# A change to a kernel

A Trainium2 kernel in raw Bass. Each change is traced through the code before it is run; then its result is given, and at the end why.

## The inputs

From the reference program:

~~~python
D_MODEL = 1024
BATCH = 1
SEQ = 256
DEPTH = 2
N_BRANCH = 4
HEAD_DIM = 64
BRANCH_WIDTH = D_MODEL // N_BRANCH
N_HEADS = BRANCH_WIDTH // HEAD_DIM
NORM_EPS = 1e-6
RW_DECAY_LORA = 64
RW_AAA_LORA = 64
RW_GATE_LORA = 128
RW_DECAY_SCALE = 0.606531
RW_LN_EPS = 64e-5
SB_BLOCK = 128
RET_CHUNK = 128
RET_GN_EPS = 1e-5
ROPE_BASE = 10000.0
CONV_WIDTH = 31
CONV_LN_EPS = 1e-5
D_FF = 2816
N_EXPERTS = 8
TOP_K = 2
D_FF_EXPERT = 1408
MOE_BLOCK = 256
RW_IN = 3 * BRANCH_WIDTH + RW_DECAY_LORA + RW_AAA_LORA + RW_GATE_LORA
SB_IN = 3 * BRANCH_WIDTH
RET_IN = 4 * BRANCH_WIDTH
CONV_IN = 2 * BRANCH_WIDTH
N_IN = RW_IN + SB_IN + RET_IN + CONV_IN
MIX_SPLITS = [RW_IN, RW_IN + SB_IN, RW_IN + SB_IN + RET_IN]
RW_SPLITS = [BRANCH_WIDTH, 2 * BRANCH_WIDTH, 3 * BRANCH_WIDTH,
             3 * BRANCH_WIDTH + RW_DECAY_LORA, 3 * BRANCH_WIDTH + RW_DECAY_LORA + RW_AAA_LORA]
N_A_LAYERS = DEPTH // 2
N_B_LAYERS = DEPTH - N_A_LAYERS
LRU_WIDTH = D_MODEL
LRU_HEADS = 8
def setup_inputs(seed=0):
    out = dict(first_inputs(seed))
    for name, value in second_inputs(seed + 1).items():
        if name != "x":
            out[name + "_2"] = value
    return out
def setup_inputs(seed=0):
    import zlib
    import numpy as np
    out = dict(_drawn_inputs(seed))
    spreads = {}
    factors = {'rw_k_k': 3.069,
     'rw_ln_b': 8.0,
     'conv_b': 4.878,
     'conv_ln_b': 8.0,
     'a_norm_2': 5.052,
     'a_gate_b_2': 8.0,
     'kv_norm_2': 8.0,
     'k_norm_2': 8.0,
     'cmp_pos_2': 28.139,
     'cmp_b1_2': 51.428,
     'cmp_b2_2': 37.368,
     'b_norm_2': 8.0,
     'b_gate_b_2': 64.0,
     'q_norm_2': 8.0,
     'f_norm_2': 3.169}
    for name, (base, spread) in spreads.items():
        noise = np.random.default_rng([zlib.crc32(name.encode()), seed]).standard_normal(out[name].shape)
        drawn = base * np.exp(spread * noise) if base else spread * noise
        out[name] = __import__('jax').numpy.asarray(drawn.astype(out[name].dtype))
    for name, factor in factors.items():
        out[name] = (out[name] * factor).astype(out[name].dtype)
    return out
~~~

## The kernel

This version passes the check below. Parts that the changes do not touch are left out, as marked.

~~~python
from contextlib import ExitStack
import numpy as np
import concourse.bass as bass
from concourse import mybir
F32 = mybir.dt.float32
F32R = mybir.dt.float32r
I32 = mybir.dt.int32
U32 = mybir.dt.uint32
ALU = mybir.AluOpType
ACT = mybir.ActivationFunctionType
AX = mybir.AxisListType.X
P = 128
T = 256
TT = T // P
D = 1024
KT = D // P
HD = 64
NH = 4
NHQ = 16
G = 4
# ... lines 21 to 25 left out
LN_EPS = 1e-5
TAPS = 31
TAPS2 = 4
# ... lines 29 to 35 stand in the diff
HID = 256
NEG = -1e30
LEVELS = 7
# ... lines 39 to 43 left out
SLAB = 4096
RING = 3
IN_SLABS, OUT_SLABS = 6, 3
EXPERT_SLABS = IN_SLABS + OUT_SLABS
HALF_SLAB = SLAB // 2
OUT_UNIT = 2 * IN_SLABS
OUT_UNITS = 2 * OUT_SLABS
UNITS = [*range(FT), *range(OUT_UNIT, OUT_UNIT + OUT_UNITS)]
SPLIT_BUFS = 3
# ... lines 53 to 57 left out
    place, at = {}, 0
# ... lines 59 to 81 left out
        at, n = CONSTS[name]
# ... lines 83 to 130 left out
def parameter_array(a):
    c = np.zeros((P, N_PARAMS), np.float32)
    def put(name, v, rows=slice(0, P)):
        at, n = PARAMS[name]
# ... lines 135 to 161 left out
    w2 = a["cmp_w2_2"].reshape(2, 2, P, HD)
# ... lines 163 to 171 left out
def weight_stream(a):
    slabs = []
    def add(w):
        w = w.reshape(P, -1)
        slab = np.zeros((P, SLAB), np.float32)
        slab[:, :w.shape[1]] = w
        slabs.append(slab)
    def rows(w):
        return w.reshape(-1, P, w.shape[-1]).transpose(1, 0, 2)
    def wide(w):
        for n in range(0, w.shape[1], 512):
            cut = w[:, n:n + 512]
            if cut.shape[1] < 512:
                cut = np.concatenate([cut, np.zeros((cut.shape[0], 512 - cut.shape[1]), np.float32)], 1)
            add(rows(cut))
    def expert(w1, w3, w2):
        for f in range(0, FE, 2 * P):
            pad = np.zeros((D, max(0, f + 2 * P - FE)), np.float32)
            cut = rows(np.concatenate([w1[:, f:f + 2 * P], pad, w3[:, f:f + 2 * P], pad], 1))
# ... lines 191 to 196 stand in the diff
        order = [w[:, 0:rw], w[:, rw:rw + 512], w[:, sb:sb + 512],
                 w[:, rw + 512:sb], w[:, sb + 512:sb + 768], w[:, sb + 768:ret], w[:, ret:]]
        wide(np.concatenate(order, 1))
        for i in range(4):
            wide(a["w_gate"][l, i])
        for i in range(0, 4, 2):
            add(rows(np.concatenate([a["w_branch"][l, b] for b in BRANCH_ORDER[i:i + 2]])))
        wide(a["w_out"][l])
        if l == 0:
            for h in range(2):
                s = slice(h * FE, h * FE + FE)
# ... lines 208 to 214 stand in the diff
            w = a["f_w_in_2"][l]
            expert(w[:, :2 * FE][:, s], w[:, 2 * FE:][:, s], a["f_w_out_2"][l][s])
    wide(a["a_w_in_2"][0])
    add(a["a_gate_w_2"][0].transpose(2, 0, 1, 3))
# ... lines 219 to 231 left out
        self.sem, self.names, self.count = sem, names, 0
    def at(self, name, rnd=0):
        return rnd * len(self.names) + self.names.index(name) + 1
    def mark(self, ins, name, rnd=0):
# ... lines 236 to 241 left out
        self.eng, self.sem, self.count = eng, sem, 0
# ... lines 243 to 245 left out
    def run(self, ins, steps=None, name=None, rnd=0):
        if steps is None:
            self.count += 1
            ins.then_inc(self.sem, 1)
            self.eng.wait_ge(self.sem, self.count)
        else:
            self.eng.wait_ge(steps.sem, steps.mark(ins, name, rnd))
def build(nc, stream, consts_in, params_in, x_in, out):
    n_slabs = stream.shape[0]
    assert EXPERT_SLABS % RING == 0
    with ExitStack() as ctx:
        def sb(name, shape, dt=F32):
            return ctx.enter_context(nc.sbuf_tensor(name, shape, dt))
        def sem(name):
            return ctx.enter_context(nc.semaphore(name))
# ... lines 261 to 263 left out
        ring = sb("ring", [P, RING, SLAB])
        consts = sb("consts", [P, N_CONSTS])
        params = sb("params", [P, N_PARAMS])
        small = sb("small", [P, 256])
        router_gates = sb("router_gates", [P, TT, NE])
        crowded = sb("crowded", [P, 1], I32)
        top_index = sb("top_index", [P, TT, 8], U32)
        glu = sb("glu", [P, 2, T])
        with ExitStack() as shared:
            def split_operand(name, shape, dt=F32R):
                return shared.enter_context(nc.sbuf_tensor(name, shape, dt))
            w_hi = split_operand("w_hi", [P, SPLIT_BUFS, HALF_SLAB])
            w_lo = split_operand("w_lo", [P, SPLIT_BUFS, HALF_SLAB])
# ... lines 277 to 282 stand in the diff
            at, n = CONSTS[name]
            return consts[:, at:at + n]
        def par(name, i=0, n=1, rows=slice(0, P)):
            at, _ = PARAMS[name]
            return params[rows, at + i:at + i + n]
        def w(at, *dims, rows=slice(0, P)):
            n = 1
            for d in dims:
                n *= d
            ap = work[rows, at:at + n]
            return ap if len(dims) == 1 else ap.rearrange(
                "p (a b) -> p a b" if len(dims) == 2 else "p (a b c) -> p a b c", **dict(zip("abc", dims)))
        def bank(b, n=1, rows=slice(0, P)):
            return banks[rows, b:b + n, :].rearrange("p a b -> p (a b)")
        def grid(ap, a):
            return ap.rearrange("p (a b) -> p a b", a=a)
# ... lines 299 to 305 left out
        PT, VT, BR, SIG, MATS, INV, MX = 0, 5632, 6656, 8704, 16896, 20992, 25088
# ... lines 307 to 310 left out
        MERGED = SIG + 512 * 4 * BRANCH_ORDER[0]
        pT = w(PT, 22, T)
# ... lines 313 to 324 stand in the diff
        loaded = sem("loaded")
        landed = [sem(f"landed{i}") for i in range(RING)]
        slab_used = sem("slab_used")
# ... lines 328 to 353 left out
        glu_full, glu_silu, glu_done = sem("glu_full"), sem("glu_silu"), sem("glu_done")
        ffn_added = sem("ffn_added")
        input_half, input_hi, input_lo = sem("input_half"), sem("input_hi"), sem("input_lo")
        unit_hi, unit_lo = sem("unit_hi"), sem("unit_lo")
        hidden_hi, hidden_lo = sem("hidden_hi"), sem("hidden_lo")
# ... lines 359 to 367 stand in the diff
        lru_conv = sem("lru_conv")
        LR_V = Steps(sem("lru_vector"), "rate", "square0", "done0", "square1", "done1")
# ... lines 370 to 385 left out
        FIRST_EXPERT = {"dense": 0, "moe": 2, "f0": 2 + NE, "f1": 4 + NE}
        MIX, REC, ATT = 7 + 8 + 2 + 2, 4 + 1 + 2, 3 + 2 + 2 + 2
# ... lines 388 to 393 stand in the diff
        TASKS = [(g, a, b) for g in range(G) for a in range(TT) for b in range(2)]
        def at_s(k):
# ... lines 396 to 403 left out
        def wait_unit_free(eng, name, h, u):
            before, part = u - SPLIT_BUFS, 2 * SPLIT[name] + h
            if before >= OUT_UNIT:
                eng.wait_ge(out_used, part * OUT_UNITS + before - OUT_UNIT + 1)
            elif before >= 0:
                eng.wait_ge(glu_full, (FIRST_EXPERT[name] + h) * FT + min(before, FT - 1) + 1)
            elif part:
                eng.wait_ge(out_used, part * OUT_UNITS + before + 1)
# ... lines 412 to 417 left out
        def _(sp):
# ... lines 419 to 421 left out
            def load_slab(slot, n, cols=SLAB):
                sp.dma_start(ring[:, slot % RING, 0:cols], stream[n, :, 0:cols]).then_inc(landed[slot % RING], 16)
            def singles(first, last):
                for n in range(first, last):
                    if n >= RING:
                        sp.wait_ge(slab_used, n + 1 - RING)
                    load_slab(n, n)
            def parts(first, count):
                with sp.Fori(0, count) as e:
                    for j in range(EXPERT_SLABS):
                        sp.wait_ge(slab_used, e * EXPERT_SLABS + (first + j + 1 - RING))
# ... lines 433 to 443 left out
            sp.wait_ge(ffn_added, 4 * (FIRST_EXPERT["f1"] + 2) + 1)
# ... lines 445 to 447 left out
        def _(pool):
            def ffn_split(name):
                for h in range(2):
                    for t in range(FT):
                        pool.wait_ge(glu_done, (h + FIRST_EXPERT[name]) * FT + t + 2)
                        n = (h + 2 * SPLIT[name]) * FT + t + 1
                        pool.tensor_copy(g_hi[:, t, :], hidden[:, t, :]).then_inc(hidden_hi, 1)
# ... lines 455 to 460 stand in the diff
                RW_G.mark(pool.memset(w(MATS, 4096), 0.0), "zeroed", l)
                pool.wait_ge(RW_V.sem, RW_V.at("mats1", l))
                for n in range(LEVELS):
# ... lines 464 to 466 left out
                    mask = consts[:, at + n * P:at + n * P + P].unsqueeze(1).to_broadcast([P, 8, P])
                    RW_G.mark(pool.tensor_tensor(w(LEVEL_AT, 8, P), w(MATS, 8, P), mask, ALU.mult),
# ... lines 469 to 474 stand in the diff
        def _(act):
            chain = Chain(act, a_chain)
            run = chain.run
            def f(out_, in_, func, **kw):
                return act.activation(out_, in_, func, **kw)
            def norm(n):
# ... lines 481 to 488 left out
                for a in range(TT):
                    if n in (2, 4, 6):
                        after = FIRST_EXPERT[{2: "moe", 4: "f0", 6: "f1"}[n]]
                        act.wait_ge(ffn_added, 4 * after + 1 - 2 * (TT - 1 - a))
# ... lines 493 to 505 left out
            def win(l, halves):
                for q in halves:
                    act.wait_ge(win_full, 13 * l + q + 1)
                    src = banks[:, 6 + q % 2, :]
                    if q < 8:
                        dst = w(PT + 512 * q, 512)
                    elif q < 10:
                        dst = vt[:, q - 8, :]
                    else:
                        dst = w(PT + 512 * (q - 2), 512)
                    chain.to(f(dst, src, ACT.Copy), win_out, 13 * l + q + 1)
            def gate(l, n):
                act.wait_ge(gate_full, 16 * l + n + 1)
                f(w(SIG + 512 * n, 512), banks[:, 6 + n % 2, :], ACT.Sigmoid).then_inc(gate_out, 1)
# ... lines 520 to 602 left out
            def split_unit(name, h, u):
                first = FIRST_SLAB[name] + h * EXPERT_SLABS
                n = first + u // 2
                act.wait_ge(landed[n % RING], 16 * (n // RING + 1))
                wait_unit_free(act, name, h, u)
                f(w_hi[:, u % SPLIT_BUFS, 0:unit_cols(u)], unit_of_ring(u, first), ACT.Copy).then_inc(unit_hi, 1)
            def split_input(n, i):
# ... lines 610 to 613 left out
                f(h_hi[:, 4 * i:4 * i + 4, :], hT[:, 4 * i:4 * i + 4, :], ACT.Copy).then_inc(input_hi, 1)
            def ffn_split(name, n, gain):
# ... lines 616 to 619 left out
                for h in range(2):
                    for t in range(FT):
                        act.wait_ge(glu_full, (h + FIRST_EXPERT[name]) * FT + t + 1)
                        act.wait_ge(glu_done, (h + FIRST_EXPERT[name]) * FT + t)
                        f(glu[:, t % 2, :], banks[:, 4 + t % 4, 0:T], ACT.Silu).then_inc(glu_silu, 1)
# ... lines 625 to 630 left out
            def ffn(name):
                first = FIRST_EXPERT[name]
                with act.Fori(0, N_PARTS[name]) as e:
                    for t in range(FT):
# ... lines 635 to 652 stand in the diff
                for q in range(8):
                    act.wait_ge(ain_full, q + 1)
                    src = banks[:, 4 + q % 4, :]
                    if q < 4:
                        ins = f(w(512 * q, 512), src, ACT.Gelu_apprx_tanh)
                    else:
                        dst = w(2048, KT, T + 4)[:, 2 * (q - 4):2 * (q - 4) + 2, 3:3 + T]
# ... lines 660 to 662 left out
                for i in range(2):
                    heads = range(4 * i, 4 * i + 4)
                    for h in heads:
                        act.wait_ge(ag_full, h + 1)
                        src = banks[:, 4 + h % 4, :]
# ... lines 668 to 680 left out
            def keys_and_queries():
                for n in range(2):
                    act.wait_ge(kv_full, n + 1)
                    src = grid(banks[:, 4 + n, :], 2)
                    dst = w(KC + 1024 * n, G, T)
# ... lines 686 to 717 left out
            def hidden_layer(v):
                act.wait_ge(KV_P.sem, KV_P.at(f"hidden{v}"))
# ... lines 720 to 736 left out
            def at_copy(k):
# ... lines 738 to 744 left out
                f(at_t(k)[:, 0:n], bank(4, 2)[:, 0:n], ACT.Copy).then_inc(at_copied, 1)
            def at_store(u):
                g, a = u // TT, u % TT
                act.wait_ge(at_out, u + 1)
                f(w(22016, KT, T)[:, 2 * g:2 * g + 2, a * P:a * P + P], grid(bank(6)[:, 0:2 * P], 2),
                  ACT.Copy).then_inc(at_stored, 1)
# ... lines 751 to 772 left out
                    act.wait_ge(RT_V.sem, RT_V.at("flag"))
# ... lines 774 to 789 left out
        def _(pe):
# ... lines 791 to 797 left out
            def mm(out_, lhsT, rhs, start=True, stop=True, **kw):
                return pe.matmul(out_, lhsT, rhs, start=start, stop=stop, **kw)
            pending = []
            def used(full, value):
                pending.append((full, value))
            def release():
                while pending:
                    pe.wait_ge(*pending.pop())
                    pe.sem_inc(slab_used, 1)
# ... lines 807 to 983 left out
                    pe.wait_ge(RW_A.sem, RW_A.at("rows", l))
# ... lines 985 to 1051 left out
                        pe.wait_ge(RW_A.sem, RW_A.at("w1", l))
# ... lines 1053 to 1122 left out
            def slab_of_part(e, j):
                n = slab[0] + j
                pe.wait_ge(landed[n % RING], e * (16 * EXPERT_SLABS // RING) + 16 * (n // RING + 1))
                return ring[:, n % RING, :]
            def split_mm(out_, lhsT, rhs, start, stop):
                mm(out_, lhsT[0], rhs[0], start, False)
                mm(out_, lhsT[0], rhs[1], False, False)
                return mm(out_, lhsT[1], rhs[0], False, stop)
            def ffn_split(name):
                first, first_part = FIRST_EXPERT[name], 2 * SPLIT[name]
                pe.wait_ge(input_lo, 2 * SPLIT[name] + 2)
                with pe.Fori(0, 2) as e:
                    for t in range(FT):
                        if t >= 4:
                            pe.wait_ge(glu_done, (e + first) * FT + t - 2)
# ... lines 1138 to 1144 left out
                        ins.then_inc(glu_full, 1)
                    pe.wait_ge(ffn_added, (e + first) * 4 + 1)
# ... lines 1147 to 1160 left out
                pe.wait_ge(slab_used, slab[0])
            def ffn(name):
                first = FIRST_EXPERT[name]
                release()
                with pe.Fori(0, N_PARTS[name]) as e:
                    for j in range(IN_SLABS):
                        s = slab_of_part(e, j)
# ... lines 1168 to 1177 stand in the diff
                    pe.wait_ge(ffn_added, (e + first) * 4 + 1)
                    for k in range(FT):
                        if k % 4 == 0:
                            s = slab_of_part(e, IN_SLABS + k // 4)
                        pe.wait_ge(glu_done, (e + first) * FT + k + 2)
                        for b in range(4):
                            at = (k % 4) * D + (b % 2) * 512
                            ins = mm(banks[:, b, :], w(k * T + (b // 2) * P, P), s[:, at:at + 512],
                                     k == 0, k == FT - 1)
                        release()
# ... lines 1188 to 1251 stand in the diff
                    for q in range(2):
                        fill(s, q, ain_full, ain_out, 0, 2 * c + q, q == 1)
                release()
# ... lines 1255 to 1269 left out
            def hidden_layer(v):
# ... lines 1271 to 1279 left out
                used(KV_P.sem, KV_P.at(f"hidden{v}"))
            def query(q):
# ... lines 1282 to 1288 left out
                if q % 2:
                    used(Q_P.sem, Q_P.at(f"full{q}"))
# ... lines 1291 to 1300 left out
            def keys_and_queries():
                for c in range(2):
                    s = take()
                    for q in range(2):
                        two_tiles(s, q, banks[:, 4 + 2 * c + q, :]).then_inc(kv_full, 1)
# ... lines 1306 to 1308 left out
                for a in range(TT):
                    pe.wait_ge(kv_out, a + 1)
                    token_tile(s, a, banks[:, 4 + a, :], hT).then_inc(kv_full, 1)
# ... lines 1312 to 1436 left out
                    pe.wait_ge(RT_V.sem, RT_V.at("chosen"))
# ... lines 1438 to 1445 left out
                    pe.wait_ge(RT_V.sem, RT_V.at("flag"))
# ... lines 1447 to 1465 left out
        def _(dve):
            chain = Chain(dve, v_chain)
            run = chain.run
            tt, ts, stt = dve.tensor_tensor, dve.tensor_scalar, dve.scalar_tensor_tensor
            MUL, ADD, SUB, MAX = ALU.mult, ALU.add, ALU.subtract, ALU.max
# ... lines 1471 to 1489 left out
            def ffn_split(name):
# ... lines 1491 to 1493 left out
                for h in range(2):
# ... lines 1495 to 1506 left out
                    for b in range(4):
                        xs = x[:, b // 2, (b % 2) * 512:(b % 2) * 512 + 512]
# ... lines 1509 to 1596 left out
                            run(dve.tensor_copy(w(at, 8, P), bc(const("ident"), 8)))
# ... lines 1598 to 1755 left out
            def project(r):
                for c in range(2):
                    dve.wait_ge(proj_full, 2 * r + c + 1)
                    for a in range(TT):
                        xs = x[:, a, 512 * c:512 * c + 512]
# ... lines 1761 to 1765 left out
            def route():
# ... lines 1767 to 1775 left out
                run(tt(small[:, 6:8], top[:, :, 1], top[:, :, 0], SUB), RT_V, "gap")
                dve.wait_ge(RT_A.sem, RT_A.at("exp"))
# ... lines 1778 to 1784 stand in the diff
                           ALU.is_equal, MUL))
                    run(ts(tmp, const("experts"), idx[:, a, 1:2], small[:, 10 + a:11 + a], ALU.is_equal, MUL))
                    run(tt(router_gates[:, a, :], router_gates[:, a, :], tmp, ADD))
                    run(ts(tmp, const("experts"), idx[:, a, 0:1], None, ALU.is_equal))
                    ins = stt(chosen[:, a, 0:NE], const("experts"), idx[:, a, 1:2], tmp, ALU.is_equal, ADD)
                    if a:
                        run(ins, RT_V, "chosen")
                    else:
                        run(ins)
                run(dve.tensor_copy(gate_of[:, :, 0:NE], router_gates[:, :, :]))
                dve.wait_ge(RT_P.sem, RT_P.at("slots"))
# ... lines 1796 to 1840 stand in the diff
                    for t in range(FT):
                        dve.wait_ge(glu_silu, (e + first) * FT + t + 1)
                        tt(w(t * T, T), glu[:, t % 2, :], banks[:, 4 + t % 4, T:2 * T], MUL).then_inc(glu_done, 1)
                    dve.wait_ge(slab_used, e * EXPERT_SLABS + LAST_MOE_SLAB)
                    dve.wait_ge(ffn_added, (e + first) * 4 + 1)
                    for b in range(4):
                        xs = x[:, b // 2, (b % 2) * 512:(b % 2) * 512 + 512]
                        stt(xs, banks[:, b, :], gates_[:, b // 2, bass.ds(e, 1)], xs, MUL, ADD).then_inc(ffn_added, 1)
                dve.wait_ge(ffn_added, 4 * (first + N_PARTS[name]) + 1)
# ... lines 1850 to 1909 left out
            def keys_and_queries():
# ... lines 1911 to 1915 left out
                for v in range(2):
                    src = w(KC + 1024 * v, G, T).rearrange("p g (n s) -> p s g n", s=CS)
# ... lines 1918 to 1976 left out
            def cmp_mask():
                dve.wait_ge(CA_P.sem, CA_P.at("scores"))
                for r in range(2):
                    for a in range(TT):
                        src = grid(bank(4 + r)[:, 8 * a * NC:8 * (a + 1) * NC], 8)
# ... lines 1982 to 2048 left out
~~~

## The check

Each version is built for the chip and then run in the instruction-level simulator with its race detector on. The run must end, and the outputs must be finite and agree with the reference within bounds. A version can fail by a data race, a semaphore race, a deadlock, NaN or inf, wrong values, a read of memory that it has not written, or a refusal by the build. The simulator fills memory that was never written with NaN and refuses most reads of bytes that still belong to an earlier tile.

## Change 1, to the kernel above

~~~diff
--- before.py
+++ after.py
@@ -29,7 +29,7 @@
 NE = 8
 FE = 1408
 FT = FE // P
-CAP = 96
+CAP = 128
 LRU_C = 8.0
 CB, CS = 32, 16
 NC = (T - CB) // CS + 1
@@ -191,6 +191,11 @@
             add(cut.reshape(P, KT, 2, 2, P).transpose(0, 3, 1, 2, 4))
         for f in range(0, FE, 4 * P):
             add(rows(w2[f:f + 4 * P]))
+    def token_expert(w1, w3, w2):
+        for f in range(0, FE, 2 * P):
+            add(rows(np.concatenate([w1[:, f:f + 2 * P], w3[:, f:f + 2 * P]], 1)))
+        for f in range(0, FE, 4 * P):
+            add(rows(w2[f:f + 4 * P]))
     for l in range(2):
         w = a["w_in"][l]
         rw, sb, ret = 1024, 1792, 2816
@@ -208,7 +213,7 @@
                 expert(a["ffn_w1"][0][:, s], a["ffn_w3"][0][:, s], a["ffn_w2"][0][s])
         else:
             for e in range(NE):
-                expert(a["moe_w1"][0, e], a["moe_w3"][0, e], a["moe_w2"][0, e])
+                token_expert(a["moe_w1"][0, e], a["moe_w3"][0, e], a["moe_w2"][0, e])
     def ffn(l):
         for h in range(2):
             s = slice(h * FE, h * FE + FE)
@@ -277,6 +282,7 @@
             h_hi, h_lo = split_operand("h_hi", [P, KT, T]), split_operand("h_lo", [P, KT, T])
             g_hi, g_lo = split_operand("g_hi", [P, FT, T]), split_operand("g_lo", [P, FT, T])
             hidden = split_operand("hidden", [P, FT, T], F32)
+            sel_turned = split_operand("sel_turned", [P, 2, TT * P])
         work = sb("work", [P, 27136])
         banks = ctx.enter_context(nc.psum_tensor("banks", [P, 8, 512], F32))
         def const(name, *index):
@@ -313,12 +319,16 @@
         vt = w(VT, TT, 512)
         br = w(BR, KT, T)
         sig = w(SIG, 4 * KT, T)
-        sel = w(3072, TT, CAP)
-        sel_gate = w(3264, TT, CAP)
-        sel_turned = w(3456, TT * P, rows=slice(0, CAP))
-        gathered = w(3712, KT, CAP)
-        result = w(4480, D, rows=slice(0, CAP))
-        chosen, slot, gate_of = (w(5504 + 32 * i, TT, 16) for i in range(3))
+        flat_hidden = hidden[:, :, :].rearrange("p a b -> p (a b)")
+        gathered = grid(flat_hidden[:, 0:KT * CAP], KT)
+        sel = grid(flat_hidden[:, 1024:1024 + TT * CAP], TT)
+        token_hidden = grid(flat_hidden[:, 1280:1280 + 4 * P], 2)
+        input_parts = (h_hi[:, 0:4, :].rearrange("p a (b s) -> p (a b) s", b=2),
+                       h_lo[:, 0:4, :].rearrange("p a (b s) -> p (a b) s", b=2))
+        result_parts = (h_hi[:, 4:8, :].rearrange("p a b -> p (a b)"), h_lo[:, 4:8, :].rearrange("p a b -> p (a b)"))
+        hidden_parts = (g_hi[:, :, :].rearrange("p a (b s) -> p (a b) s", b=2),
+                        g_lo[:, :, :].rearrange("p a (b s) -> p (a b) s", b=2))
+        chosen, slot, gate_of = (w(26112 + 32 * i, TT, 16) for i in range(3))
         KC, EXW, HIDN, KR, KD, VSW, QR, GA, KCM, VCM = 0, 2048, 3968, 4224, 6272, 8320, 9344, 11392, 11520, 11584
         HB, KSQ, QSQ = 12288, 14336, 16896
         Q_BANK = (6, 7, 4, 5)
@@ -359,9 +369,15 @@
         out_used = sem("out_used")
         RT_P = Steps(sem("router_products"), "logits", "slots")
         RT_V = Steps(sem("router_vector"), "gap", "chosen", "flag")
-        sp_selected, sp_inputs, sp_gathered = sem("sp_selected"), sem("sp_inputs"), sem("sp_gathered")
-        sp_result, sp_scattered, sp_added = sem("sp_result"), sem("sp_scattered"), sem("sp_added")
-        sp_copied, sp_turned = sem("sp_copied"), sem("sp_turned")
+        moe_hi, moe_lo, moe_low_share = sem("moe_hi"), sem("moe_lo"), sem("moe_low_share")
+        moe_used = sem("moe_used")
+        moe_selected, moe_gathered, moe_taken = sem("moe_selected"), sem("moe_gathered"), sem("moe_taken")
+        moe_input_hi, moe_input_lo = sem("moe_input_hi"), sem("moe_input_lo")
+        moe_sel_turned, moe_slot_gate = sem("moe_sel_turned"), sem("moe_slot_gate")
+        moe_silu, moe_glu = sem("moe_silu"), sem("moe_glu")
+        moe_turned, moe_hidden_hi, moe_hidden_lo = sem("moe_turned"), sem("moe_hidden_hi"), sem("moe_hidden_lo")
+        moe_result_hi, moe_result_lo = sem("moe_result_hi"), sem("moe_result_lo")
+        moe_scattered, moe_added = sem("moe_scattered"), sem("moe_added")
         RT_A = Steps(sem("router_scalar"), "exp")
         ain_full, ain_out = sem("ain_full"), sem("ain_out")
         ag_full, ag_out = sem("lru_gate_full"), sem("lru_gate_out")
@@ -388,6 +404,15 @@
         LAST_MOE_SLAB = 2 * MIX + 3 * EXPERT_SLABS
         FIRST_SLAB = {"dense": MIX, "f0": 2 * MIX + 10 * EXPERT_SLABS + REC,
                       "f1": 2 * MIX + 12 * EXPERT_SLABS + REC + ATT}
+        FIRST_MOE_SLAB = 2 * MIX + 2 * EXPERT_SLABS
+        MOE_UNITS = FT + OUT_UNITS
+        def moe_unit(g):
+            e, u = g // MOE_UNITS, g % MOE_UNITS
+            j, half_ = (u // 2, u % 2) if u < FT else (IN_SLABS + (u - FT) // 2, (u - FT) % 2)
+            cols = D if u == MOE_UNITS - 1 and FT % 2 else HALF_SLAB
+            return FIRST_MOE_SLAB + e * EXPERT_SLABS + j, half_ * HALF_SLAB, cols
+        def moe_low_cols(cols):
+            return cols * 3 // 4
         SPLIT = {"dense": 0, "f0": 1, "f1": 2}
         SPLIT_NORMS = {1: "dense", 5: "f0", 7: "f1"}
         N_PARTS = {"dense": 2, "moe": NE, "f0": 2, "f1": 2}
@@ -455,6 +480,18 @@
                         pool.wait_ge(hidden_hi, n)
                         pool.tensor_tensor(g_lo[:, t, :], hidden[:, t, :], g_hi[:, t, :].bitcast(F32),
                                            ALU.subtract).then_inc(hidden_lo, 1)
+            def experts_short():
+                for g in range(NE * MOE_UNITS):
+                    n, at, cols = moe_unit(g)
+                    c = moe_low_cols(cols)
+                    pool.wait_ge(moe_hi, g + 1)
+                    pool.tensor_tensor(w_lo[:, g % SPLIT_BUFS, c:cols], ring[:, n % RING, at + c:at + cols],
+                                       w_hi[:, g % SPLIT_BUFS, c:cols].bitcast(F32),
+                                       ALU.subtract).then_inc(moe_low_share, 1)
+                    if g + 1 == NE * MOE_UNITS or moe_unit(g + 1)[0] != n:
+                        pool.wait_ge(moe_lo, g + 1)
+                        pool.wait_ge(moe_low_share, g + 1)
+                        pool.sem_inc(slab_used, 1)
             for l in range(2):
                 if l:
                     pool.wait_ge(NORM_V.sem, NORM_V.at("diagonal", 2 * l))
@@ -469,6 +506,9 @@
                               f"M{n}", l)
                 if l == 0:
                     ffn_split("dense")
+            pool.wait_ge(RT_V.sem, RT_V.at("flag"))
+            with pool.If(pool.value_load(crowded[0:1, 0:1], min_val=0, max_val=1) == 0):
+                experts_short()
             ffn_split("f0")
             ffn_split("f1")
         @block.scalar
@@ -635,18 +675,73 @@
                         act.wait_ge(glu_full, (e + first) * FT + t + 1)
                         act.wait_ge(glu_done, (e + first) * FT + (t if t >= 2 else 1))
                         f(glu[:, t % 2, :], banks[:, 4 + t % 4, 0:T], ACT.Silu).then_inc(glu_silu, 1)
+            def moe_split(g):
+                if g >= NE * MOE_UNITS:
+                    return
+                n, at, cols = moe_unit(g)
+                act.wait_ge(landed[n % RING], 16 * (n // RING + 1))
+                if g >= SPLIT_BUFS:
+                    act.wait_ge(moe_used, g - SPLIT_BUFS + 1)
+                f(w_hi[:, g % SPLIT_BUFS, 0:cols], ring[:, n % RING, at:at + cols], ACT.Copy).then_inc(moe_hi, 1)
+            def moe_inputs(e):
+                if e >= NE:
+                    return
+                act.wait_ge(moe_taken, e + 1)
+                f(input_parts[0], gathered, ACT.Copy).then_inc(moe_input_hi, 1)
+            def moe_turned_selection(e):
+                if e >= NE:
+                    return
+                act.wait_ge(moe_sel_turned, e + 1)
+                if e >= 2:
+                    act.wait_ge(moe_scattered, 2 * e - 2)
+                f(sel_turned[:, e % 2, :], bank(4)[:, 0:TT * P], ACT.Copy)
+                f(small[:, 176 + e % 2:177 + e % 2], bank(4)[:, TT * P:TT * P + 1], ACT.Copy).then_inc(moe_slot_gate, 1)
+            def moe_hidden(e, j):
+                s = IN_SLABS * e + j
+                n = 2 if j < IN_SLABS - 1 else 1
+                act.wait_ge(moe_turned, s + 1)
+                f(hidden_parts[0][:, FT * (e % 2) + 2 * j:FT * (e % 2) + 2 * j + n, :],
+                  grid(bank(2 + s % 2)[:, 0:n * P], n), ACT.Copy).then_inc(moe_hidden_hi, 1)
+            def moe_silu_of(e, j):
+                s = IN_SLABS * e + j
+                n = 2 * P if j < IN_SLABS - 1 else P
+                act.wait_ge(moe_used, MOE_UNITS * e + min(2 * j + 2, FT))
+                if s >= 2:
+                    act.wait_ge(moe_glu, s - 1)
+                f(glu[:, s % 2, 0:n], banks[:, s % 2, 0:n], ACT.Silu).then_inc(moe_silu, 1)
+            def moe_result(e):
+                act.wait_ge(moe_used, MOE_UNITS * (e + 1))
+                act.wait_ge(moe_slot_gate, e + 1)
+                if e:
+                    act.wait_ge(moe_scattered, 2 * e)
+                f(result_parts[0], bank(4, 2), ACT.Copy, scale=small[:, 176 + e % 2:177 + e % 2]).then_inc(moe_result_hi, 1)
             def experts_short():
-                first = FIRST_EXPERT["moe"]
-                with act.Fori(0, NE) as e:
-                    for t in range(FT):
-                        act.wait_ge(glu_full, (e + first) * FT + t + 1)
-                        act.wait_ge(glu_done, (e + first) * FT + (t if t >= 2 else 1))
-                        f(glu[:, t % 2, 0:CAP], banks[:, 6 + t % 2, 0:CAP], ACT.Silu).then_inc(glu_silu, 1)
-                    act.wait_ge(sp_inputs, e + 2)
-                    act.wait_ge(sp_scattered, e + 1)
-                    f(grid(sel_turned, 2), banks[0:CAP, 4:6, 384:512], ACT.Copy).then_inc(sp_turned, 1)
-                    act.wait_ge(sp_result, e + 1)
-                    f(result, bank(0, 2, rows=slice(0, CAP)), ACT.Copy).then_inc(sp_copied, 1)
+                for g in range(SPLIT_BUFS):
+                    moe_split(g)
+                moe_inputs(0)
+                moe_turned_selection(0)
+                for e in range(NE):
+                    g = MOE_UNITS * e
+                    for j in range(IN_SLABS - 1):
+                        moe_split(g + 2 * j + 3)
+                        if j:
+                            moe_hidden(e, j - 1)
+                        moe_silu_of(e, j)
+                        moe_split(g + 2 * j + 4)
+                    moe_turned_selection(e + 1)
+                    moe_silu_of(e, IN_SLABS - 1)
+                    moe_hidden(e, IN_SLABS - 2)
+                    moe_split(g + 13)
+                    moe_hidden(e, IN_SLABS - 1)
+                    moe_split(g + 14)
+                    moe_split(g + 15)
+                    moe_inputs(e + 1)
+                    moe_split(g + 16)
+                    moe_split(g + 17)
+                    moe_split(g + 18)
+                    moe_result(e)
+                    moe_split(g + 19)
+                act.sem_inc(glu_silu, NE * FT)
             def lru():
                 run(f(small[:, 16:24], par("a_lambda", 0, KT), ACT.Abs))
                 run(f(small[:, 16:24], small[:, 16:24], ACT.Exp, scale=-1.0), LR_A, "lambda")
@@ -1168,10 +1263,11 @@
                         for t in range(2 * j, min(2 * j + 2, FT)):
                             if t >= 4:
                                 pe.wait_ge(glu_done, (e + first) * FT + t - 2)
+                            n = 4 * P if j < IN_SLABS - 1 else 2 * P
                             for m in range(2):
-                                c = (t % 2) * HALF_SLAB + m * P
+                                c = (t % 2) * P + m * n // 2
                                 ins = feature_tile(banks[:, 4 + t % 4, m * T:m * T + T],
-                                                   lambda k: s[:, k * 2 * P + c:k * 2 * P + c + P])
+                                                   lambda k: s[:, k * n + c:k * n + c + P])
                             ins.then_inc(glu_full, 1)
                             release()
                         used(glu_full, (e + first) * FT + min(2 * j + 2, FT))
@@ -1188,64 +1284,89 @@
                         if k % 4 == 3 or k == FT - 1:
                             ins.then_inc(slab_used, 1)
                 slab[0] += EXPERT_SLABS * N_PARTS[name]
-            def gather():
+            def moe_wait_unit(g):
+                pe.wait_ge(moe_lo, g + 1)
+                pe.wait_ge(moe_low_share, g + 1)
+            def moe_gather(e):
+                if e >= NE:
+                    return
+                pe.wait_ge(moe_selected, e + 1)
+                if e >= 2:
+                    pe.wait_ge(moe_added, 2 * (e - 1))
                 for k in range(KT):
-                    o = bank(4 + k // 4)[:, (k % 4) * CAP:(k % 4) * CAP + CAP]
+                    o = bank(6 + k // 4)[:, (k % 4) * CAP:(k % 4) * CAP + CAP]
                     for a in range(TT):
                         ins = mm(o, scr[:, a * D + k * P:a * D + k * P + P], sel[:, a, :], a == 0, a == TT - 1)
-                return ins
-            def scatter():
-                for b in range(4):
-                    ins = mm(bank(b), sel_turned[:, (b // 2) * P:(b // 2) * P + P],
-                             result[:, (b % 2) * 512:(b % 2) * 512 + 512])
-                ins.then_inc(sp_scattered, 1)
+                ins.then_inc(moe_gathered, 1)
+                if e >= 2:
+                    pe.wait_ge(moe_result_lo, e - 1)
+                for a in range(TT):
+                    pe.transpose(bank(4)[:, a * P:a * P + P], sel[:, a, :], const("ident"))
+                for a in range(TT):
+                    ins = mm(bank(4)[:, TT * P:TT * P + 1], sel[:, a, :], gate_of[:, a, e:e + 1], a == 0, a == TT - 1)
+                ins.then_inc(moe_sel_turned, 1)
+            def moe_scatter(e, r):
+                pe.wait_ge(moe_result_lo, e + 1)
+                pe.wait_ge(moe_taken, e + 1)
+                if r or e:
+                    pe.wait_ge(moe_added, 2 * e + r)
+                for h in range(2):
+                    for i in range(2):
+                        ins = mm(bank(6 + h), sel_turned[:, e % 2, r * P:r * P + P],
+                                 result_parts[i][:, h * 512:h * 512 + 512], i == 0, i == 1)
+                ins.then_inc(moe_scattered, 1)
+            def moe_turn(e, j):
+                s = IN_SLABS * e + j
+                pe.wait_ge(moe_glu, s + 1)
+                if s >= 2:
+                    pe.wait_ge(moe_hidden_lo, s - 1)
+                for c in range(2 if j < IN_SLABS - 1 else 1):
+                    ins = pe.transpose(bank(2 + s % 2)[:, c * P:c * P + P], token_hidden[:, s % 2, c * P:c * P + P], const("ident"))
+                ins.then_inc(moe_turned, 1)
             def experts_short():
-                first = FIRST_EXPERT["moe"]
-                pe.wait_ge(sp_selected, 1)
-                gather().then_inc(sp_gathered, 1)
-                with pe.Fori(0, NE) as e:
-                    pe.wait_ge(sp_inputs, e + 1)
+                moe_gather(0)
+                for e in range(NE):
+                    pe.wait_ge(moe_input_lo, e + 1)
                     for j in range(IN_SLABS):
-                        s = slab_of_part(e, j)
-                        for t in range(2 * j, min(2 * j + 2, FT)):
-                            if t >= 2:
-                                pe.wait_ge(glu_done, (e + first) * FT + t)
-                            for m in range(2):
-                                for k in range(KT):
-                                    at = (t % 2) * HALF_SLAB + k * 2 * P + m * P
-                                    ins = mm(banks[:, 6 + t % 2, m * P:m * P + CAP], s[:, at:at + P],
-                                             gathered[:, k, :], k == 0, k == KT - 1)
-                            ins.then_inc(glu_full, 1)
-                            release()
-                            if t == 5:
-                                pe.wait_ge(sp_copied, e + 1)
-                                pe.wait_ge(sp_turned, e + 1)
-                                scatter()
-                            if t == 8:
-                                pe.wait_ge(sp_selected, e + 2)
-                                gather()
-                                for a in range(TT):
-                                    ins = pe.transpose(banks[0:CAP, 4 + a, 384:512], sel_gate[:, a, :], const("ident"))
-                                ins.then_inc(sp_gathered, 1)
-                        used(glu_full, (e + first) * FT + min(2 * j + 2, FT))
-                    pe.wait_ge(sp_added, 4 * e + 5)
+                        s = IN_SLABS * e + j
+                        if s >= 2:
+                            pe.wait_ge(moe_glu, s - 1)
+                        units = 2 if j < IN_SLABS - 1 else 1
+                        n = units * 256
+                        for i in range(units):
+                            g = MOE_UNITS * e + 2 * j + i
+                            moe_wait_unit(g)
+                            for q in range(KT // units):
+                                k = q + i * (KT // units)
+                                ins = split_mm(banks[:, s % 2, 0:n], [v[:, k, :] for v in input_parts],
+                                               [v[:, g % SPLIT_BUFS, q * n:q * n + n] for v in (w_hi, w_lo)],
+                                               k == 0, k == KT - 1)
+                            ins.then_inc(moe_used, 1)
+                            if i == 0 and j:
+                                moe_turn(e, j - 1)
+                        if e and j in (1, 2):
+                            moe_scatter(e - 1, j - 1)
+                        if j == 4:
+                            moe_gather(e + 1)
+                    pe.wait_ge(moe_slot_gate, min(e + 2, NE))
                     for k in range(FT):
-                        if k % 4 == 0:
-                            s = slab_of_part(e, IN_SLABS + k // 4)
-                        pe.wait_ge(glu_done, (e + first) * FT + k + 2)
+                        g = MOE_UNITS * e + FT + k // 2
+                        if k % 2 == 0:
+                            moe_wait_unit(g)
+                        pe.wait_ge(moe_hidden_lo, IN_SLABS * e + k // 2 + 1)
                         for b in range(2):
-                            at = (k % 4) * D + b * 512
-                            ins = mm(bank(b, rows=slice(0, CAP)), w(k * CAP, CAP), s[:, at:at + 512],
-                                     k == 0, k == FT - 1)
-                        release()
-                        if k % 4 == 3:
-                            ins.then_inc(slab_used, 1)
-                    ins.then_inc(sp_result, 1)
-                    pe.wait_ge(sp_result, e + 1)
-                    pe.sem_inc(slab_used, 1)
-                pe.wait_ge(sp_copied, NE + 1)
-                pe.wait_ge(sp_turned, NE + 1)
-                scatter()
+                            at = (k % 2) * D + b * 512
+                            ins = split_mm(bank(4 + b), [v[:, FT * (e % 2) + k, :] for v in hidden_parts],
+                                           [v[:, g % SPLIT_BUFS, at:at + 512] for v in (w_hi, w_lo)],
+                                           k == 0, k == FT - 1)
+                        if k % 2 or k == FT - 1:
+                            ins.then_inc(moe_used, 1)
+                        if k == 1:
+                            moe_turn(e, IN_SLABS - 1)
+                for r in range(TT):
+                    moe_scatter(NE - 1, r)
+                pe.sem_inc(glu_full, NE * FT)
+                pe.wait_ge(slab_used, FIRST_MOE_SLAB + NE * EXPERT_SLABS)
             def lru():
                 for c in range(4):
                     s = take()
@@ -1778,7 +1899,7 @@
                 run(ts(small[:, 8:10], small[:, 4:6], 1.0, None, ADD))
                 run(dve.reciprocal(small[:, 8:10], small[:, 8:10]))
                 run(tt(small[:, 10:12], small[:, 8:10], small[:, 4:6], MUL))
-                run(dve.memset(w(5504, 96), 0.0))
+                run(dve.memset(w(26112, 96), 0.0))
                 for a in range(TT):
                     tmp = small[:, 160:160 + NE]
                     run(ts(router_gates[:, a, :], const("experts"), idx[:, a, 0:1], small[:, 8 + a:9 + a],
@@ -1796,45 +1917,99 @@
                 run(dve.tensor_copy(slot[:, :, 0:NE], grid(bank(1)[:, 0:2 * NE], 2)))
                 run(dve.tensor_reduce(small[:, 12:13], bank(1)[:, 2 * NE:3 * NE], AX, MAX))
                 run(ts(crowded[:, :], small[:, 12:13], float(CAP), None, ALU.is_gt), RT_V, "flag")
-            def select(dst, weight, e):
+            def moe_select(e):
+                if e >= NE:
+                    return
+                if e:
+                    dve.wait_ge(moe_sel_turned, e)
                 for a in range(TT):
-                    ins = ts(dst[:, a, :], const("slots"), slot[:, a, bass.ds(e, 1)], weight[:, a, bass.ds(e, 1)],
-                             ALU.is_equal, MUL)
-                return ins
-            def take_inputs():
-                src = banks[:, 4:6, 0:4 * CAP].rearrange("p b (k s) -> p b k s", k=4)
+                    ins = ts(sel[:, a, :], const("slots"), slot[:, a, e:e + 1], chosen[:, a, e:e + 1], ALU.is_equal, MUL)
+                ins.then_inc(moe_selected, 1)
+            def moe_split(g):
+                if g >= NE * MOE_UNITS:
+                    return
+                n, at, cols = moe_unit(g)
+                c = moe_low_cols(cols)
+                dve.wait_ge(moe_hi, g + 1)
+                tt(w_lo[:, g % SPLIT_BUFS, 0:c], ring[:, n % RING, at:at + c],
+                   w_hi[:, g % SPLIT_BUFS, 0:c].bitcast(F32), SUB).then_inc(moe_lo, 1)
+            def moe_take(e):
+                if e >= NE:
+                    return
+                dve.wait_ge(moe_gathered, e + 1)
                 gain = par("norm_ffn1", 0, KT).rearrange("p (b k) -> p b k", b=2).unsqueeze(3)
-                tt(gathered.rearrange("p (b k) s -> p b k s", b=2), src, gain.to_broadcast([P, 2, 4, CAP]),
-                   MUL).then_inc(sp_inputs, 1)
-            def add_scattered(e):
-                dve.wait_ge(sp_scattered, e + 1)
-                dve.wait_ge(sp_added, 4 * e + 1)
-                for b in range(4):
-                    xs = x[:, b // 2, (b % 2) * 512:(b % 2) * 512 + 512]
-                    tt(xs, xs, bank(b), ADD).then_inc(sp_added, 1)
+                if e:
+                    dve.wait_ge(moe_input_lo, e)
+                tt(gathered.rearrange("p (b k) s -> p b k s", b=2),
+                   banks[:, 6:8, :].rearrange("p b (k s) -> p b k s", k=4),
+                   gain.to_broadcast([P, 2, 4, CAP]), MUL).then_inc(moe_taken, 1)
+            def moe_inputs(e):
+                if e >= NE:
+                    return
+                dve.wait_ge(moe_input_hi, e + 1)
+                tt(input_parts[1], gathered, input_parts[0].bitcast(F32), SUB).then_inc(moe_input_lo, 1)
+            def moe_glu_of(e, j):
+                s = IN_SLABS * e + j
+                n = 2 * P if j < IN_SLABS - 1 else P
+                dve.wait_ge(moe_silu, s + 1)
+                if s >= 2:
+                    dve.wait_ge(moe_turned, s - 1)
+                tt(token_hidden[:, s % 2, 0:n], glu[:, s % 2, 0:n], banks[:, s % 2, n:2 * n], MUL).then_inc(moe_glu, 1)
+            def moe_hidden(e, j):
+                s = IN_SLABS * e + j
+                n = 2 if j < IN_SLABS - 1 else 1
+                at = FT * (e % 2) + 2 * j
+                dve.wait_ge(moe_hidden_hi, s + 1)
+                tt(hidden_parts[1][:, at:at + n, :], grid(bank(2 + s % 2)[:, 0:n * P], n),
+                   hidden_parts[0][:, at:at + n, :].bitcast(F32), SUB).then_inc(moe_hidden_lo, 1)
+            def moe_result(e):
+                dve.wait_ge(moe_result_hi, e + 1)
+                if e:
+                    dve.wait_ge(moe_scattered, 2 * e)
+                stt(result_parts[1], bank(4, 2), small[:, 176 + e % 2:177 + e % 2], result_parts[0].bitcast(F32),
+                    MUL, SUB).then_inc(moe_result_lo, 1)
+            def moe_add(e, r):
+                dve.wait_ge(moe_scattered, 2 * e + r + 1)
+                if e:
+                    dve.wait_ge(moe_added, 2 * e)
+                tt(x[:, r, :], x[:, r, :], bank(6, 2), ADD).then_inc(moe_added, 1)
             def experts_short():
-                first = FIRST_EXPERT["moe"]
-                dve.memset(result, 0.0).then_inc(sp_copied, 1)
-                dve.memset(sel_turned, 0.0).then_inc(sp_turned, 1)
-                dve.memset(small[:, 13:14], 0.0).then_inc(sp_added, 1)
-                select(sel, chosen, 0).then_inc(sp_selected, 1)
-                dve.wait_ge(sp_gathered, 1)
-                take_inputs()
-                with dve.Fori(0, NE) as e:
-                    dve.wait_ge(sp_gathered, e + 1)
-                    select(sel_gate, gate_of, e)
-                    select(sel, chosen, e + 1).then_inc(sp_selected, 1)
-                    for t in range(FT):
-                        dve.wait_ge(glu_silu, (e + first) * FT + t + 1)
-                        tt(w(t * CAP, CAP), glu[:, t % 2, 0:CAP], banks[:, 6 + t % 2, P:P + CAP], MUL)\
-                            .then_inc(glu_done, 1)
-                        if t == 6:
-                            add_scattered(e)
-                    dve.wait_ge(sp_gathered, e + 2)
-                    take_inputs()
-                add_scattered(NE)
-                dve.wait_ge(sp_added, 4 * NE + 5)
-                dve.sem_inc(ffn_added, 4 * NE)
+                moe_select(0)
+                moe_split(0)
+                moe_take(0)
+                moe_split(1)
+                moe_inputs(0)
+                moe_select(1)
+                moe_split(2)
+                for e in range(NE):
+                    g = MOE_UNITS * e
+                    for j in range(IN_SLABS - 1):
+                        moe_split(g + 2 * j + 3)
+                        if j:
+                            moe_hidden(e, j - 1)
+                        moe_glu_of(e, j)
+                        moe_split(g + 2 * j + 4)
+                        if e and j in (1, 2):
+                            moe_add(e - 1, j - 1)
+                    moe_glu_of(e, IN_SLABS - 1)
+                    moe_hidden(e, IN_SLABS - 2)
+                    moe_split(g + 13)
+                    moe_take(e + 1)
+                    moe_hidden(e, IN_SLABS - 1)
+                    moe_split(g + 14)
+                    moe_split(g + 15)
+                    moe_inputs(e + 1)
+                    moe_select(e + 2)
+                    moe_split(g + 16)
+                    moe_split(g + 17)
+                    moe_split(g + 18)
+                    moe_result(e)
+                    moe_split(g + 19)
+                for r in range(TT):
+                    moe_add(NE - 1, r)
+                    dve.wait_ge(moe_added, 2 * NE - 1 + r)
+                    dve.sem_inc(ffn_added, 2 if r else 4 * NE - 2)
+                dve.sem_inc(glu_done, NE * FT)
             def ffn(name, gates_):
                 first = FIRST_EXPERT[name]
                 with dve.Fori(0, N_PARTS[name]) as e:
~~~

### Trace

1. The hunks in order.
 - `CAP` 96 to 128, which sizes `sel`, `gathered` and the `crowded` threshold.
 - `token_expert` gives a new slab layout for the MoE weights.
 - `sel_turned` [P,2,256] F32R joins the shared block.
 - Views are laid over `hidden`, `h_hi/h_lo` and `g_hi/g_lo`; `chosen/slot/gate_of` move to work 26112.
 - Eight `sp_*` semaphores become twenty `moe_*` ones.
 - `moe_unit` gives 17 units per expert.
 - Pool gains an `If` with its own `experts_short`.
 - Scalar, PE and vector `experts_short` are rewritten, unrolled over 8 experts. Banks: 0/1 in-products, 2/3 turns, 4/5 result and turned selection, 6/7 gather and scatter.
 - PE `ffn("moe")` indexing changes.
 - The memset moves with `chosen`.

2. Space and aliasing. `shared` closes before `work` is allocated, so the split operands and `work` share bytes. In floats: `w_hi` 0–6144, `w_lo` to 12288, `h_hi` to 14336, `h_lo` to 16384, `g_hi` to 19200, `g_lo` to 22016, `hidden` to 24832, `sel_turned` to 25344. Is 26112–26208 clear? Yes, it lies above 25344 and below 27136. `work` is the larger, so the block adds no space. The declaration of `scr` is left out, so its separation rests on unseen lines. The width of `const("slots")` is left out too; it had to be 96 when `CAP` was 96.

3. Views. `gathered` 0–1024, `sel` 1024–1280 and `token_hidden` 1280–1792 are disjoint inside 2816. `input_parts` takes h rows 0–3 (8×128), `result_parts` rows 4–7 (1024). `hidden_parts` is 22×128, indexed `FT*(e%2)+k`, at most 21. All fit.

4. Slab layout. For f = 0 the slab is 8 rows of 512: 256 of w1, then 256 of w3. For f = 1280 each row is 128+128. Fallback: `c = (t%2)*P + m*n//2` with n = 512 or 256 picks w1 or w3 correctly. `moe_unit`: u = 10 is slab 5, half 0, 2048 columns; u = 16 is slab 8, half 1, 1024 columns, matching 11 rows of 1024 in slabs of four. PE takes 4 k per unit with n = 512, or 8 k with n = 256; both span 2048. The indices close.

5. Operand legality. `split_mm` sees F32R on both sides, written by ACT, DVE or Pool. The gather, the transposes and the one-column gate product use F32 operands. Pool touches only SBUF: `ring`, `w_hi`, `w_lo`. Each vector instruction has at most one PSUM input, as the Trainium skill's PSUM page requires. Outputs to PSUM come only from PE.

6. Prologue, e = 0. DVE `moe_select(0)` gives selected 1. PE `moe_gather(0)` fills banks 6/7, then bank 4 columns 0–256, giving gathered 1 and sel_turned 1. Successive groups in a bank clear only bits, so finished columns keep their data, by the skill's PSUM page. DVE takes (taken 1), ACT writes input hi, DVE input lo; PE starts on `moe_input_lo >= 1`. `moe_select(1)` waits for sel_turned 1, so `sel` is not overwritten early.

7. Deadlock, e = 0, j = 1. PE does unit 2 (used 3), then `moe_turn(0,0)` waits for glu 1. DVE reaches it after `moe_split(3)`, for which ACT needs used 1 and silu needs used 2: both were met at j = 0. ACT's `moe_split(5)` needs used 3, signalled before the turn. At general j the turn needs glu(j−1), behind split 2j+1, needing used 2j−1. No cycle there.

8. Tail of e = 0. ACT `moe_turned_selection(1)` needs sel_turned 2, from PE's gather at j = 4. That gather needs selected 2, already issued. Silu of j = 5 needs used 11. PE's unit 10 precedes its turn, so this is met. `moe_turn(0,5)` runs after k = 1 and needs glu 6 and hidden_lo 4; unit 11 was split at j = 4. DVE then does hidden(4), split 13, take(1), hidden(5). Split 14 needs used 12 (k = 1), split 16 needs used 14 (k = 5), split 18 needs used 16 (k = 9, unit 15 ready). Result needs used 17 (k = 10, unit 16 split before it). All advance.

9. Pool and the ring. For each unit Pool waits `moe_hi`, subtracts its quarter, and after a slab's last unit waits both low counts before `slab_used` +1: nine per expert. ACT's ring read is covered by `moe_hi`, DVE's by `moe_lo`. `w_hi` slot reuse waits `moe_used >= g-2`; PE used unit g−3 only after both low parts. PE's final wait is `FIRST_MOE_SLAB + 72`, matching. Is a pending PE release lost now that `release()` is gone? The removed loop had no release ahead of its `Fori` and would have repeated any earlier entry in each trip, so the list must be empty on entry.

10. Bank 4 at gather(1). `if e >= 2` skips the result wait, so could PE overwrite bank 4 while ACT still copies selection 0? PE at j = 4 has waited `moe_glu >= 3`; that needs silu 3, which ACT issued after the selection copies. The skill makes ACT a strict FIFO, and the kernel already relies on the last operation's increment covering earlier ones (`select` incremented only after its second write). The result product then waits `moe_slot_gate` 2. At e = 7 gather(8) returns at once, but scatter(6) has waited `moe_result_lo` 7. Closed.

11. Banks 6/7. Of `moe_taken`, scatter(0,0) waits only for 1, although take(1) also reads these banks. PE had already waited `moe_input_lo >= 2`, which follows take(1) on DVE. Scatter(0,1) waits added 1. Gather(2) waits added 2. Scatter at e = 1, j = 1 and 2 pairs with DVE's adds at the same j, each behind splits g+6 and g+8 needing used g+4 and g+6, units done before the scatter. No cycle or overlap.

12. Remaining buffers. `glu` slot s waits glu s−1; `token_hidden` waits turned s−1; banks 2/3 wait hidden_lo s−1. `sel_turned` parity for e = 2 waits scattered 2, which also covers both readers of `small[:,176]`. `moe_result` at e waits scattered 2e. ACT's own read of the scale waits `moe_slot_gate`. Input overwrite at e = 0 comes after ACT waited used 13, past all input products.

13. Exit counts. `glu_full` 22+88 = 110 = 10·11, and `glu_silu` and `glu_done` jump by 88 too. `ffn_added` goes 9+30 = 39 after row 0, then 41 after row 1, matching norm 4's waits of 39 and 41. The `sem_inc`s follow waits on `moe_added` 15 and 16, so the x writes have landed. PE's next use of banks 6/7 depends on the normalisation, whose `NORM_V` steps follow the last add on DVE.

14. Conditional entry. Pool waits for `flag` before loading `crowded`. If crowded is 1 Pool skips, and no `moe_*` semaphore is awaited in PE's `ffn`. The other engines' branch lines are left out. Values: unmatched slots have zero gate; the gate is applied as the result's scale; hi and lo of the result both go through the 0/1 selection. Sums agree with the old algorithm.

15. No fault found. The riskiest new access is the write of bank 4 in `moe_gather(1)`, closed by `pe.wait_ge(moe_glu, s - 1)` through ACT's order. What remains is unseen: the width of `slots`, the place of `scr`, and the count of semaphores. The forecast is that it passes.

Verdict before the run: it passes the check (chance of passing: 80 in 100).

### Result

The version passed the check. It also gave the right result on a Trainium2 chip.

## Why change 1 passed

A near version failed with a semaphore race:

~~~text
SemaphoreRace: PE (I-9274) increments semaphore 104:slab_used from 128 to 129 and is not ordered after SP (I-303)'s wait for it >= 128, which can be met by Pool (I-1123) (incremented it to 128) and also by this update: on hardware the wait may pass after either.
~~~

From that version to this one:

~~~diff
--- before.py
+++ after.py
@@ -1367,4 +1367,5 @@
                     moe_scatter(NE - 1, r)
                 pe.sem_inc(glu_full, NE * FT)
+                pe.wait_ge(slab_used, FIRST_MOE_SLAB + NE * EXPERT_SLABS)
             def lru():
                 for c in range(4):
~~~

The weakest place is the hand-over of `slab_used`. In the new branch Pool frees the ring: after a slab's last unit it waits `moe_lo` and `moe_low_share`, then does `pool.sem_inc(slab_used, 1)`. PE waits on the same two counts in `moe_wait_unit`, which come before Pool's increment, so the end of PE's products does not show that Pool's last release has happened.

`FIRST_MOE_SLAB` is 2·19 + 2·9 = 56, and 56 + 8·9 = 128. `pe.wait_ge(slab_used, FIRST_MOE_SLAB + NE * EXPERT_SLABS)` therefore holds PE until Pool has brought the count to 128. Only then can PE, which counts releases itself in the next phase, add one.

The near version lacks that line, its only difference. Its message has SP waiting for 128, Pool incrementing to 128, and PE incrementing to 129 without order: PE's update could stand in for Pool's. That PE increment is likely a `release()` after the MoE layer; the message gives no source line. Slab 127 is the last slab of the MoE experts. PE's last `moe_wait_unit` already waits for both low counts, so the reads of that slab are done before PE's increment. What the message reports is the unordered count, and no overwrite of the slab is shown.

The deciding rule comes from the message: a wait must not be met by a different increment that is ordered neither after the wait nor after the increments that the wait counts.

The trace in hindsight. Step 9 came nearest: it recounted nine releases per expert and found "PE's final wait is `FIRST_MOE_SLAB + 72`, matching", that is 128. It checked the number but not the purpose, that two engines increment `slab_used` and PE's next increment must come after Pool's last one or after SP's wait for it. Step 15 named the bank 4 write as riskiest instead.

Step 10 leans on ACT's strict FIFO as if it gave completion order, supported by the vector engine's `select`; that is an inference. Step 2 rested on left-out lines for `scr` and `slots`, step 14 for the branch lines, and step 9 inferred the empty release list. The pass settles the doubts on `slots`, `scr` and the semaphore count for this version.

To carry over. When a change moves the increments of a shared semaphore to another engine for one phase, check that the engine that increments it next first waits for the phase's final count, or that its increment is ordered after the waits it could meet or after the increments that those waits count, since sharing the same input waits does not order the two increments.
